# A change to a kernel

A Trainium2 kernel in Tile. Each change is traced through the code before it is run; then its result is given, and at the end why.

## The inputs

From the reference program:

~~~python
D_MODEL = 1024
BATCH = 1
SEQ = 512
DEPTH = 2
N_A_LAYERS = DEPTH // 2
N_B_LAYERS = DEPTH - N_A_LAYERS
N_DENSE_FFN = (DEPTH + 1) // 2
N_MOE_FFN = DEPTH // 2
S5_GROUP = 16
S5_GROUPS = D_MODEL // S5_GROUP
S5_STATE = 64
S5_DT_MIN = 1e-3
S5_DT_MAX = 1e-1
MLA_HEADS = 8
QK_NOPE = 128
QK_ROPE = 64
V_DIM = 128
Q_LORA = 256
KV_LORA = 128
ROPE_THETA = 10000.0
Q_BLOCK = 128
FFN_DIM = 2816
N_EXPERTS = 8
TOP_K = 2
EXPERT_DIM = 3584
ROUTE_BLOCK = 128
ALPHA = (2.0 * DEPTH) ** 0.25
BETA = (8.0 * DEPTH) ** -0.25
LN_EPS = 1e-5
RMS_EPS = 1e-6
kernel_name = 'yoco_s5_mla_moe_deepnorm'
~~~

The reference program's inputs, by name, type and shape:

~~~text
x: float32 [1, 512, 1024]
s5_lam_re: float32 [1, 64, 64]
s5_lam_im: float32 [1, 64, 64]
s5_log_step: float32 [1, 64]
s5_b_re: float32 [1, 64, 64, 16]
s5_b_im: float32 [1, 64, 64, 16]
s5_c_re: float32 [1, 64, 16, 64]
s5_c_im: float32 [1, 64, 16, 64]
s5_d: float32 [1, 1024]
s5_w_glu: float32 [1, 1024, 2048]
mla_q_w_a: float32 [1, 1024, 256]
mla_q_norm: float32 [1, 256]
mla_q_w_b: float32 [1, 256, 1536]
mla_o_w: float32 [1, 1024, 1024]
kv_w_a: float32 [1024, 192]
kv_norm: float32 [128]
kv_w_b: float32 [128, 2048]
ffn_w_in: float32 [1, 1024, 5632]
ffn_w_out: float32 [1, 2816, 1024]
moe_router: float32 [1, 1024, 8]
moe_w_in: float32 [1, 8, 1024, 7168]
moe_w_out: float32 [1, 8, 3584, 1024]
ln_g: float32 [2, 2, 1024]
ln_b: float32 [2, 2, 1024]
~~~

## The kernel

This version passes the check below. Parts that the changes do not touch are left out, as marked.

~~~python
import math
from contextlib import ExitStack
import concourse.bass as bass
import concourse.tile as tile
from concourse import mybir
F = mybir.dt.float32
R = mybir.dt.float32r
H = mybir.dt.float16
I32 = mybir.dt.int32
AF = mybir.ActivationFunctionType
OP = mybir.AluOpType
AX = mybir.AxisListType
D = 1024
KD = 8
SEQ = 512
TT = 4
G, NP, GC = 64, 64, 16
L = 8
NJ = SEQ // L
FFN = 2816
NF = FFN // 128
HEADS = 8
NE = 8
ED = 3584
# ... lines 25 to 42 stand in the diff
    def __init__(self, a, b):
        self.t = [a, b]
    def __getitem__(self, key):
        k = key[1]
        if isinstance(k, slice):
            return self.t[k.start // 4][(key[0], slice(k.start % 4, k.start % 4 + k.stop - k.start)) + key[2:]]
        return self.t[k // 4][(key[0], k % 4) + key[2:]]
class Stream:
    def __init__(self, k, chunks):
        self.k, self.chunks = k, chunks
        self.raw, self.out = {}, {}
        self.loaded = self.split = 0
# ... lines 55 to 63 left out
    def convert(self, upto, alloc=None, eng=None, scale=None):
        nc = self.k.nc
        eng = eng or nc.vector
# ... lines 67 to 92 left out
class Kernel:
    def __init__(self, tc, A, out, dev=None):
        self.tc, self.nc, self.A, self.out = tc, tc.nc, A, out
# ... lines 96 to 108 left out
    def consts(self):
# ... lines 110 to 112 left out
        nc.gpsimd.iota(jp, pattern=[[1, 128]], base=0, channel_multiplier=-1)
# ... lines 114 to 117 left out
        self.identh = p.tile([128, 128], H, name="identh")
        nc.vector.tensor_scalar(self.identh, jp, 0.0, None, op0=OP.is_equal)
        self.maskr = p.tile([128, 128], R, name="maskr")
        nc.vector.tensor_scalar(self.maskr, jp, 0.0, NEG, op0=OP.is_gt, op1=OP.mult)
        self.before = p.tile([128, 128], H, name="before")
        nc.vector.tensor_scalar(self.before, jp, 0.0, None, op0=OP.is_gt)
        self.ones = p.tile([128, 128], H, name="ones")
        nc.vector.memset(self.ones, 1.0)
        self.sm = self.pool("small", "left")
    def small(self, shape, name, dtype=F, bufs=4):
        return self.sm.tile(shape, dtype, name=name, tag=name, bufs=bufs)
    def rsqrt(self, vs, mul, add):
        V = self.nc.vector
        n = vs[0].shape[1]
        w = [(v, *(self.small([128, 4], "rs_" + c)[:, :n] for c in "hyt")) for v in vs]
        for v, h, y, t in w:
            V.tensor_scalar(h, v, -0.5 * mul, -0.5 * add, op0=OP.mult, op1=OP.add)
        for v, h, y, t in w:
            V.tensor_scalar(y.bitcast(I32), h.bitcast(I32), -0.5, RSQRT, op0=OP.mult, op1=OP.add)
        for _ in range(3):
            if n == 1:
                for v, h, y, t in w:
                    V.scalar_tensor_tensor(t, y, y, h, op0=OP.mult, op1=OP.mult)
            else:
                for v, h, y, t in w:
                    V.tensor_mul(t, y, y)
                for v, h, y, t in w:
                    V.tensor_mul(t, t, h)
            for v, h, y, t in w:
                V.scalar_tensor_tensor(y, t, 1.5, y, op0=OP.add, op1=OP.mult)
        return [y for v, h, y, t in w]
    def load_gb(self, layer, which, eng=None):
        g = self.gbp.tile([128, 2, D], F, name="gb", tag="gb", bufs=1)
# ... lines 151 to 153 left out
        self.gb = g
        self.junk = self.gbp.tile([128, D], mybir.dt.bfloat16, name="junk", tag="junk", bufs=1)
    def ln(self, x, sums):
# ... lines 157 to 160 left out
        self.ln_gb(x)
        yield
    def ln_sq(self, x, sums):
        nc = self.nc
        V = nc.vector
        nm = self.small([128, 1], "ln_nm")
        if sums.shape[1] == 2:
            V.tensor_scalar(nm, sums[:, 0:1], sums[:, 1:2], -1.0 / D, op0=OP.add, op1=OP.mult)
        else:
            V.tensor_reduce(nm, sums, axis=AX.X, op=OP.add)
            V.tensor_scalar(nm, nm, -1.0 / D, None, op0=OP.mult)
        ss = self.small([128, 1], "ln_ss")
        nc.scalar.activation(self.junk, x, AF.Square, bias=nm, accum_out=ss)
        return x, nm, ss
    def ln_norm(self, ms):
        nc = self.nc
        rs = self.rsqrt([ss for _, _, ss in ms], 1.0 / D, 1e-5)
        nbs = [self.small([128, 1], "ln_nb") for _ in ms]
        for (x, nm, ss), r, nb in zip(ms, rs, nbs):
            nc.vector.tensor_mul(nb, nm, r)
        for (x, nm, ss), r, nb in zip(ms, rs, nbs):
# ... lines 182 to 189 stand in the diff
        return self.ps.tile([128, 512], F, name=name, tag="ps", bufs=8)
    def transpose_tt(self, src, tt):
        nc = self.nc
        for hf in range(2):
            p = self.bank()
            for i in range(4):
                k = hf * 4 + i
                nc.tensor.transpose(p[:, i * 128:(i + 1) * 128], src[:, k * 128:(k + 1) * 128], self.ident)
            pv = p.rearrange("p (k t) -> p k t", k=4)
            hi = self.xh[:, hf * 4:hf * 4 + 4, tt * 128:(tt + 1) * 128]
            nc.scalar.activation(hi, pv, AF.Copy)
            nc.vector.tensor_sub(self.xl[:, hf * 4:hf * 4 + 4, tt * 128:(tt + 1) * 128], pv, hi.bitcast(F))
    def warm(self, n):
        p = self.bank("warm").rearrange("p (a b) -> p a b", a=4)
        for _ in range(n):
            self.nc.tensor.matmul(p, self.identr, self.identr[:, None].to_broadcast([128, 4, 128]), start=True, stop=True)
    def mm3(self, out, lh, ll, rh, rl, first, last, **kw):
        mm = self.nc.tensor.matmul
        mm(out, lh, rh, start=first, stop=False, **kw)
        mm(out, lh, rl, start=False, stop=False, **kw)
        mm(out, ll, rh, start=False, stop=last, **kw)
# ... lines 211 to 221 left out
    def glu_quarter(self, q, st, before=None):
        acc = [self.bank("glu") for _ in range(TT)]
# ... lines 224 to 232 left out
    def glu_last(self, st):
        ws = [st.out.pop(i) for i in (6, 7)]
        ln = []
        for tt in range(TT):
            acc = self.bank("glu")
# ... lines 238 to 263 left out
        nc.vector.scalar_tensor_tensor(x, x, ALPHA, sg, op0=OP.mult, op1=OP.add, accum_out=self.lsum[:, tt, q:q + 1])
# ... lines 265 to 302 left out
    def slot(self, name, dtype=R, low=False):
        shape = [128, 4096 if dtype == H else 2048]
        if low:
            return self.sl.tile(shape, dtype, name=name, tag="s8", bufs=2)
        return self.sp.tile(shape, dtype, name=name, tag="s8", bufs=9)
    def pair(self):
        return self.slot("wh"), self.slot("wl")
    def ffn_out(self, st):
        nchunk = NF // 2
        acc = [[self.bank() for _ in range(2)] for _ in range(TT)]
# ... lines 313 to 319 left out
        for tt in range(TT):
# ... lines 321 to 329 left out
    def residual(self, tt, acc):
        sums = self.small([128, 2], "res_s")
        for hf in range(2):
            x = self.X[:, tt, hf * 512:(hf + 1) * 512]
            self.nc.vector.scalar_tensor_tensor(x, x, ALPHA, acc[hf], op0=OP.mult, op1=OP.add,
                                                accum_out=sums[:, hf:hf + 1])
# ... lines 336 to 367 left out
        self.ch, self.cl = view(self.slot("ch")), view(self.slot("cl"))
# ... lines 369 to 384 left out
        ss = self.small([128, 2], "ss")
# ... lines 386 to 388 left out
        rs, = self.rsqrt([ss], 1.0, 1e-6)
# ... lines 390 to 419 left out
        q4, t2 = (r[:, i * 512:(i + 1) * 512].rearrange("p (h v n) -> p h v n", h=HEADS, v=2) for i in range(2))
# ... lines 421 to 435 left out
        for hf in range(2):
# ... lines 437 to 445 left out
        for tt in range(TT):
# ... lines 447 to 480 left out
        nm = self.small([128, 1], "sm_m")
# ... lines 482 to 511 left out
        ph, pl = (t.rearrange("p (k t) -> p k t", k=4) for t in self.pt)
# ... lines 513 to 523 left out
    def mla(self, st):
        nc = self.nc
        c0 = self.c_mla
        X = self.X
        ln = []
        for tt, acc in enumerate(self.ffn_out(st)):
# ... lines 530 to 595 left out
        for h in range(HEADS + 1):
            if h == HEADS:
                wq = wk = qk = self.qa = self.ch = self.cl = None
            for qb in range(TT):
                if h:
                    low = self.mla_pt(qb)
# ... lines 602 to 628 left out
        self.lg = None
        for tt in range(TT):
# ... lines 631 to 635 left out
            acc = [self.bank() for _ in range(2)]
# ... lines 637 to 658 left out
    def route_t(self, tt):
# ... lines 660 to 662 left out
        for hf in range(2):
# ... lines 664 to 668 left out
            if hf:
                nc.scalar.activation(xt[:, 4:8], pv, AF.Copy)
            else:
                nc.vector.tensor_copy(xt[:, 0:4], pv)
    def route_l(self, tt):
        nc = self.nc
        if self.lg is None:
            self.lg = self.bank("lg")
        lg = self.lg
        xt = self.x3t[:, tt % 2]
        for k in range(KD):
            nc.tensor.matmul(lg[:, tt * NE:(tt + 1) * NE], xt[:, k], self.wr[:, k], start=k == 0, stop=k == KD - 1)
    def route_x(self, tt):
        nc = self.nc
        x = self.X[:, tt]
        nc.scalar.activation(self.xfh[:, tt], x, AF.Copy, scale=XS)
        nc.vector.scalar_tensor_tensor(self.xfl[:, tt], x, XS, self.xfh[:, tt], op0=OP.mult, op1=OP.subtract)
    def route(self, lg):
        nc = self.nc
        p = self.rp
        V = nc.vector
        bc = lambda a, s: a.to_broadcast(s)
# ... lines 691 to 700 stand in the diff
        def t2(name, n=TT):
            return p.tile([128, n], F, name=name)
        ev = self.iof[:, :NE]
        em = p.tile([128, NE], F, name="em")
        V.tensor_scalar(em, ev, -64.0, None, op0=OP.add)
# ... lines 706 to 744 stand in the diff
        V.tensor_reduce(rk, gt, axis=AX.X, op=OP.add)
        rh = p.tile(s88, F, name="rh")
        V.tensor_tensor(rh, bc(rk[:, None, :], s88), bc(ev[:, :, None], s88), op=OP.is_equal)
        tmp = p.tile(s88, F, name="tmp88")
        V.tensor_mul(tmp, rh, bc(ev[:, None, :], s88))
        ordf = t2("ordf", NE)
        V.tensor_reduce(ordf, tmp, axis=AX.X, op=OP.add)
# ... lines 752 to 780 stand in the diff
            nc.scalar.activation(e, d, AF.Exp)
            g = [t2("g0"), t2("g1")]
# ... lines 783 to 822 stand in the diff
        n = min(512 // cap, 4)
        for part, x in enumerate((self.xfh, self.xfl)):
            for k0 in range(0, KD, n):
                k1 = min(k0 + n, KD)
                p = self.gbank()
                for k in range(k0, k1):
                    for tt in range(TT):
                        nc.tensor.matmul(p[:, (k - k0) * cap:(k - k0 + 1) * cap], x[:, tt, k * 128:(k + 1) * 128],
                                         sel[:, tt, :cap], start=tt == 0, stop=tt == TT - 1)
                pv = p[:, :(k1 - k0) * cap].rearrange("p (k s) -> p k s", s=cap)
                if share and (part + k0 // n) % 2:
                    nc.vector.tensor_copy(t[:, part, k0:k1], pv)
                else:
                    nc.scalar.activation(t[:, part, k0:k1], pv, AF.Copy)
# ... lines 837 to 849 stand in the diff
        nc = self.nc
        wi = self.A["moe_w_in"][0].rearrange("e (k p) (v f) -> p e k v f", p=128, v=2)
        wo = self.A["moe_w_out"][0].rearrange("e (f p) d -> p e f d", p=128)
        while self.nload < min(upto, 3 * NE * NCH):
            i, part = divmod(self.nload, 3)
            r, c = MOE[i]
            e = self.ereg[r]
            t = self.big.tile([128, 2048], F, name="mraw", tag="r8", bufs=6)
            if part < 2:
                nc.sync.dma_start(t.rearrange("p (k f) -> p k f", k=KD),
                                  wi[:, bass.ds(e, 1), :, part, c * CH:(c + 1) * CH].rearrange("p o k f -> p (o k) f"))
            else:
                nc.sync.dma_start(t.rearrange("p (f d) -> p f d", d=D),
                                  wo[:, bass.ds(e, 1), 2 * c:2 * c + 2].rearrange("p o f d -> p (o f) d"))
            self.mraw[i, part] = t
            self.nload += 1
    def moe_conv(self, i, part):
        nc = self.nc
        if i >= NE * NCH:
            return
        raw = self.mraw.pop((i, part))
# ... lines 871 to 877 left out
        nc.scalar.activation(hi, raw, AF.Copy, scale=WS)
# ... lines 879 to 884 left out
    def moe_in(self, i, ft):
        nc = self.nc
        r, c = MOE[i]
        cap = CAPS[r]
# ... lines 889 to 897 left out
        h = self.hp.tile([128, max(CAPS)], F, name="hf", tag="hf", bufs=3)[:, :cap]
# ... lines 899 to 904 left out
        self.mh[i, ft] = (hh, hl)
    def moe_out(self, i):
        r, c = MOE[i]
        cap = CAPS[r]
        woh, wol = self.mw.pop(i)[2:]
        direct = cap <= 128
# ... lines 911 to 914 left out
        for ft in range(2):
            hh, hl = self.mh.pop((i, ft))
            first, last = c == 0 and ft == 0, c == NCH - 1 and ft == 1
            if direct:
                for hf in range(2):
                    s = slice(ft * D + hf * 512, ft * D + (hf + 1) * 512)
                    self.mm3(y[:cap, hf], hh, hl, woh[:, s], wol[:, s], first, last)
                continue
            for dt in range(KD):
                b, o = divmod(dt, 3)
# ... lines 925 to 930 stand in the diff
        y = self.y.pop(r)
# ... lines 932 to 944 stand in the diff
        cap = CAPS[r]
        ys = self.ys.pop(r)
        for s0 in range(0, cap, 128):
            n = min(128, cap - s0)
            yr = self.hp.tile([128, D], F, name="yr", tag="yr", bufs=2)
            for hf in range(2):
                p = self.gbank()
# ... lines 952 to 992 stand in the diff
        for part in range(3):
            self.moe_conv(0, part)
            self.moe_lo()
# ... lines 996 to 1013 stand in the diff
                    work[p].pop(0)
                    done[p] -= 1
# ... lines 1016 to 1037 stand in the diff
                if c == NCH - 1 and r != LAST:
# ... lines 1039 to 1045 stand in the diff
        nc = self.nc
# ... lines 1047 to 1092 stand in the diff
    def general(self, flag):
        nc, tc = self.nc, self.tc
        V = nc.vector
        reg = nc.values_load(flag[0:1, 0:1], min_val=0, max_val=1,
                             skip_runtime_bounds_check_because="the result of a comparison")
        with tc.If(reg > 0):
            p = self.pool("general", "right")
            ps = self.pool("general_ps", None, space=bass.MemoryType.PSUM)
            xt = p.tile([128, KD, 512], F, name="gxt")
            acc = p.tile([128, TT, D], F, name="gacc")
            for tt in range(TT):
                for k in range(KD):
                    b = ps.tile([128, 512], F, name="gp", tag="gp", bufs=6)
                    nc.tensor.transpose(b[:, :128], self.X[:, tt, k * 128:(k + 1) * 128], self.ident)
                    V.tensor_copy(xt[:, k, tt * 128:(tt + 1) * 128], b[:, :128])
                V.tensor_scalar(acc[:, tt], self.X[:, tt], ALPHA, None, op0=OP.mult)
            for e in range(NE):
                wi = self.A["moe_w_in"][0, e].rearrange("(k p) (v f) -> p k v f", p=128, v=2)
                wo = self.A["moe_w_out"][0, e].rearrange("(f p) d -> p f d", p=128)
                with tc.For_i(0, ED // 128, 1) as f:
                    w = p.tile([128, KD, 2, 128], F, name="gw", tag="gw", bufs=1)
# ... lines 1114 to 1131 left out
            for tt in range(TT):
                sums = self.small([128, 1], "fin_s")
# ... lines 1134 to 1138 left out
    def s5_loads(self):
        nc = self.nc
        A = self.A
# ... lines 1142 to 1168 left out
    def s5_tile(self, name, shape=(128, 32), dtype=F):
        return self.r2.tile(list(shape), dtype, name="s5_" + name)
    def s5_params(self):
        nc = self.nc
        V = nc.vector
        T = self.s5_tile
# ... lines 1175 to 1177 left out
        ps = self.bank()
# ... lines 1179 to 1209 left out
        nc.scalar.activation(sh, th, AF.Sin, scale=0.5)
# ... lines 1211 to 1218 left out
        m1 = T("m1")
# ... lines 1220 to 1286 left out
    def cmul(self, eng, dst, x, cf, g0, g1, conj=False):
        n = x.shape[3]
        step = min(g1 - g0, 512 // n)
        cr = cf[:, 0, None, :, None]
        ci = cf[:, 2:4] if conj else cf[:, 1:3]
        nm = "s5_ctv" if eng is self.nc.vector else "s5_ctp"
# ... lines 1293 to 1303 left out
        return bass.AP(tensor=x.tensor, offset=x.offset + x.ap[1][0], ap=[x.ap[0], [-x.ap[1][0], 2]] + list(x.ap[2:]))
# ... lines 1305 to 1323 left out
    def s5_a(self, eng, h):
        A = self.wp.tile([128, 2, 16, L * GC], F, name="s5_A", tag="wf", bufs=2)
        at = lambda t0, t1: A[:, :, :, t0 * GC:t1 * GC]
# ... lines 1327 to 1333 left out
    def s5_in(self, h, A, E):
        nc = self.nc
        V = nc.vector
        S = self.S
# ... lines 1338 to 1348 left out
        for b in range(4):
            q = self.bank()
            for hh in range(2):
                at = nxt
                if 2 * b + hh < 7:
                    nxt = trans(b + hh, 1 - hh)
                for i in range(2):
                    g = (h * 16 + b * 4 + hh * 2 + i) * 2
                    for part in range(2):
                        o = ((hh * 2 + i) * 2 + part) * 64
                        for par in range(2):
                            rows = slice(par * 64, par * 64 + 64)
# ... lines 1361 to 1366 left out
        V = self.nc.vector
# ... lines 1368 to 1372 left out
        for part in range(2):
# ... lines 1374 to 1376 left out
        V = self.nc.vector
        hs = slice(h * 16, h * 16 + 16)
        dec = self.dec[:, hs].rearrange("p g j -> p (g j)")
        for part in range(2):
# ... lines 1381 to 1385 left out
    def s5_c(self):
        nc = self.nc
        for part in range(2):
            for hf in range(2):
# ... lines 1390 to 1394 left out
                for par in range(2):
                    rows = slice(par * 64, par * 64 + 64)
                    nc.scalar.activation(self.O[rows, part, hf * 16:hf * 16 + 16, 0:GC], pv[rows, :, par], AF.Copy,
                                         scale=-1.0 if part else 1.0)
# ... lines 1399 to 1403 left out
    def s5_dd(self):
        V = self.nc.vector
# ... lines 1406 to 1410 left out
        ps = self.bank()
# ... lines 1412 to 1418 left out
    def s5_bz(self, h):
        hs = slice(h * 16, h * 16 + 16)
        for par in range(2):
            rows = slice(par * 64, par * 64 + 64)
# ... lines 1423 to 1427 left out
    def s5_k(self, h):
        nc = self.nc
        mm = nc.tensor.matmul
        T = self.T[h]
        K = self.big.tile([128, 2, 4, 128], F, name="s5_K", tag="r8", bufs=6)
        for v in range(2):
            b = self.bank()
            for k in range(4):
# ... lines 1436 to 1439 left out
                own, late = ([[self.bz[:, part * 1024 + pr * 64 + sh:part * 1024 + pr * 64 + sh + 64]
# ... lines 1441 to 1456 left out
    def s5_y(self, dp):
# ... lines 1458 to 1460 left out
        T = self.T[dp // 2]
        halves = [slice(par * 64, par * 64 + 64) for par in range(2)]
        for i in range(2):
            dt = 2 * dp + i
            p = self.bank()
            for q in range(4):
                pr = dt * 4 + q
# ... lines 1468 to 1471 left out
                for part in range(2):
                    for par, rows in enumerate(halves):
                        mm(p[rows, c], self.S[rows, part, pr, 0:NJ], self.O[rows, part, pr], start=False,
                           stop=part == 1, tile_position=(par * 64, par * 64))
# ... lines 1476 to 1478 left out
    def s5_xt(self, h):
        for x, n in ((self.xh, "xh"), (self.xl, "xl")):
            x.t[h] = self.big.tile([128, 4, 512], R, name=n, tag="r8", bufs=6)
    def s5_act(self, dp):
        nc = self.nc
        y = self.ydt.pop(dp)
        for t0 in (0, 4):
            p = self.bank()
            for t in range(4):
                nc.tensor.transpose(p[:, t * 128:(t + 1) * 128], y[:, t0 + t].rearrange("j i q c -> j (i q c)"), self.ident)
            pv = p.rearrange("p (t r j) -> p r t j", t=4, r=2)
            hi, lo = (x[:, 2 * dp:2 * dp + 2].rearrange("p r (j t) -> p r t j", t=L)[:, :, t0:t0 + 4]
                      for x in (self.xh, self.xl))
            nc.scalar.activation(hi, pv, AF.Copy)
            nc.vector.tensor_sub(lo, pv, hi.bitcast(F))
    def run(self):
        nc, tc = self.nc, self.tc
# ... lines 1496 to 1502 stand in the diff
        if phases != "moe":
            V = nc.vector
            self.r1 = self.pool("s5_1", "right")
            self.U = self.r1.tile([128, G, NJ], F, name="s5_U")
            self.S = self.r1.tile([128, 2, 32, NJ], F, name="s5_S")
            self.O = self.r1.tile([128, 2, 32, L * GC], F, name="s5_O")
            self.r3 = self.pool("s5_3", "right")
            self.r2 = self.pool("s5_2", "right")
# ... lines 1511 to 1520 left out
            nc.scalar.activation(self.s5_t(0), self.ident[:, None, :].to_broadcast([128, 32, 128]), AF.Copy, scale=0.0)
# ... lines 1522 to 1556 left out
            self.X = self.pool("x", "left").tile([128, TT, D], F, name="X")
# ... lines 1558 to 1590 left out
        else:
            self.X = self.pool("x", "left").tile([128, TT, D], F, name="X")
            self.gbp = self.pool("gb", "left")
# ... lines 1594 to 1596 left out
            nc.gpsimd.dma_start(self.X, self.A["x3"].rearrange("(t p) d -> p t d", p=128))
            self.route_setup()
            self.lg = None
            for tt in range(TT):
                self.route_t(tt)
                self.route_l(tt)
                self.route_x(tt)
            self.x3t = None
            self.sp.release()
# ... lines 1606 to 1616 stand in the diff
        self.py = self.pool("psY", None, space=bass.MemoryType.PSUM)
        self.xep = self.pool("xe", "left")
        self.xe = {}
# ... lines 1620 to 1626 stand in the diff
        self.xep.release()
        self.py.release()
        self.pg.release()
        self.general(flag)
        self.close()
def body(tc, A, out, dev=None):
# ... lines 1633 to 1638 left out
def rope_table():
    import numpy as np
    inv = np.float32(10000.0) ** (-np.arange(0, 64, 2, dtype=np.float32) / np.float32(64))
    ang = np.arange(SEQ, dtype=np.float32)[:, None] * inv[None, :]
    return np.stack([np.cos(ang), -np.sin(ang), np.sin(ang)], axis=1).astype(np.float32)
# ... lines 1644 to 1658 left out
~~~

## The check

Each version is built for the chip and then run in the instruction-level simulator with its race detector on. The run must end, and the outputs must be finite and agree with the reference within bounds. A version can fail by a data race, a semaphore race, a deadlock, NaN or inf, wrong values, a read of memory that it has not written, or a refusal by the build. The simulator fills memory that was never written with NaN and refuses most reads of bytes that still belong to an earlier tile. Tile gives a tile its slot at its first write; tiles of one tag take their slots in the order in which the code first writes them, while other ready work may be reordered; a deadlock over slots is found when the kernel is built.

## Change 1, to the kernel above

~~~diff
--- before.py
+++ after.py
@@ -25,18 +25,22 @@
 CH = 256
 NCH = ED // CH
 CAPS = (168, 152, 144, 136, 132, 128, 124, 120)
-PLAN = ((4,), (0, 7), (1, 6), (2,), (3,), (5,))
-DUE = ((0, 7), (1, 6), (2, 3), (), (5,), ())
+PLAN = ((4,), (0, 7), (1, 6), (3,), (2, 5))
+DUE = ((0, 7), (1, 6), (3, 2), (5,), ())
 RANKS = [r for ph in PLAN for r in ph]
 LAST = RANKS[-1]
-BASES = {r: sum(CAPS[q] for q in RANKS[:i]) for i, r in enumerate(RANKS)} | {LAST: 0}
-SLOTS = sum(CAPS) - CAPS[LAST]
-MOE = [(r, c) for ph in PLAN for c in range(NCH) for r in ph]
+TAIL = 10
+WAIT = 4
+LNE = 608
+STEPS = [s.split() for s in "S0,m0 S1,Q0 m1,Q1,S2,m2 r0,e0 Q2,S3,m3 e1,Q3,,r2 n2 n3".split(",")]
+MOE = [rc for ph in PLAN for rc in sorted(((r, c) for c in range(NCH) for r in ph),
+       key=lambda rc: ((rc[1] + 0.5) * (1 - TAIL / NCH if ph == PLAN[-1] and rc[0] != LAST else 1), -rc[1]))]
 ALPHA = math.sqrt(2.0)
 NEG = -1.0e30
 WS = 1024.0
 XS = 16.0
 HS = 16.0
+GS = 16384.0
 LNS = 608
 RSQRT = 519526879.0
 class Halves:
@@ -182,8 +186,8 @@
             nc.scalar.activation(x, x, AF.Identity, scale=r, bias=nb)
     def ln_gb(self, x, cut=LNS):
         nc = self.nc
-        g, b = self.gb[:, 0], self.gb[:, 1]
-        for eng, c in ((nc.vector, slice(0, cut)), (nc.gpsimd, slice(cut, D))):
+        g, b = self.gb[:x.shape[0], 0], self.gb[:x.shape[0], 1]
+        for eng, c in ((nc.vector, slice(0, cut)), (nc.gpsimd, slice(cut, D)))[cut == 0:]:
             eng.tensor_mul(x[:, c], x[:, c], g[:, c])
             eng.tensor_add(x[:, c], x[:, c], b[:, c])
     def bank(self, name="ps"):
@@ -691,10 +695,9 @@
         self.iof = p.tile([128, 256], F, name="iof")
         nc.gpsimd.iota(self.iof, pattern=[[1, 256]], base=0, channel_multiplier=0,
                        allow_small_or_imprecise_dtypes=True)
-        self.capb = p.tile([128, 2, NE], F, name="capb")
+        self.capb = p.tile([128, NE], F, name="capb")
         for r in range(NE):
-            V.memset(self.capb[:, 0, r:r + 1], float(CAPS[r]))
-            V.memset(self.capb[:, 1, r:r + 1], float(BASES[r]))
+            V.memset(self.capb[:, r:r + 1], float(CAPS[r]))
         s3 = [128, TT, NE]
         def t3(name):
             return p.tile(s3, F, name=name)
@@ -706,39 +709,27 @@
         emb = bc(em[:, None, :], s3)
         lt = t3("lt")
         V.tensor_copy(lt, lg[:, :TT * NE].rearrange("p (t e) -> p t e", t=TT))
-        m, oh = [], []
-        cur = lt
-        for i in range(2):
-            mi = t2(f"m{i}")
-            V.tensor_reduce(mi, cur, axis=AX.X, op=OP.max)
-            eq = t3(f"eq{i}")
-            V.tensor_tensor(eq, cur, bc(mi[:, :, None], s3), op=OP.is_equal)
-            V.tensor_mul(eq, eq, emb)
-            ix = t2(f"ix{i}")
-            V.tensor_reduce(ix, eq, axis=AX.X, op=OP.min)
-            o = t3(f"oh{i}")
-            V.tensor_tensor(o, emb, bc(ix[:, :, None], s3), op=OP.is_equal)
-            m.append(mi)
-            oh.append(o)
-            if i == 0:
-                cur = t3("l2")
-                V.scalar_tensor_tensor(cur, o, -3.0e38, lt, op0=OP.mult, op1=OP.add)
+        m0, m1, l2 = t2("f0"), t2("f1"), t3("l2")
         M = p.tile(s3, H, name="M")
-        V.tensor_add(M, oh[0], oh[1])
+        V.tensor_reduce(m0, lt, axis=AX.X, op=OP.max)
+        V.tensor_tensor(l2, lt, bc(m0[:, :, None], s3), op=OP.is_equal)
+        V.scalar_tensor_tensor(l2, l2, -3.0e38, lt, op0=OP.mult, op1=OP.add)
+        V.tensor_reduce(m1, l2, axis=AX.X, op=OP.max)
+        V.tensor_tensor(M, lt, bc(m1[:, :, None], s3), op=OP.is_ge)
         mc = p.tile([128, TT + 1, NE], H, name="mc")
-        V.memset(mc[:, 0], 0.0)
-        for tt in range(TT):
-            V.tensor_add(mc[:, tt + 1], mc[:, tt], M[:, tt])
+        with nc.allow_low_precision("small integers"):
+            V.tensor_reduce(mc[:, TT], M.rearrange("p t e -> p e t"), axis=AX.X, op=OP.add)
         pc = self.bank()
         nc.tensor.matmul(pc[:, 0:NE], self.ones, mc[:, TT], start=True, stop=True)
+        V.memset(mc[:, 0], 0.0)
+        for tt in range(TT - 1):
+            V.tensor_add(mc[:, tt + 1], mc[:, tt], M[:, tt])
         pp = self.bank()
         nc.tensor.matmul(pp[:, :TT * NE], self.before, M.rearrange("p t e -> p (t e)"), start=True, stop=False)
         nc.tensor.matmul(pp[:, :TT * NE], self.ones, mc[:, 0:TT].rearrange("p t e -> p (t e)"), start=False, stop=True)
         s88 = [128, NE, NE]
-        cnt = t2("cnt", NE)
-        V.tensor_copy(cnt, pc[:, :NE])
         key = t2("key", NE)
-        V.scalar_tensor_tensor(key, cnt, 8.0, ev, op0=OP.mult, op1=OP.subtract)
+        V.scalar_tensor_tensor(key, pc[:, :NE], 8.0, ev, op0=OP.mult, op1=OP.subtract)
         gt = p.tile(s88, F, name="gt")
         V.tensor_tensor(gt, bc(key[:, None, :], s88), bc(key[:, :, None], s88), op=OP.is_gt)
         rk = t2("rk", NE)
@@ -752,29 +743,56 @@
         self.order = p.tile([128, NE], I32, name="order")
         V.tensor_copy(self.order, ordf)
         pm = t3("pm")
-        pos = t3("pos")
-        V.tensor_copy(pos, pp[:, :TT * NE].rearrange("p (t e) -> p t e", t=TT))
-        V.scalar_tensor_tensor(pm, pos, 1.0, M, op0=OP.add, op1=OP.mult)
+        V.scalar_tensor_tensor(pm, pp[:, :TT * NE].rearrange("p (t e) -> p t e", t=TT), 1.0, M, op0=OP.add, op1=OP.mult)
         self.pr = p.tile([128, TT, NE], F, name="pr")
-        s4 = [128, NE, NE]
-        for tt in range(TT):
-            t4 = p.tile(s4, F, name="t4", tag="t4", bufs=2)
-            V.tensor_mul(t4, rh, bc(pm[:, tt, None, :], s4))
-            V.tensor_reduce(self.pr[:, tt], t4, axis=AX.X, op=OP.add)
+        s4 = [128, TT, NE, NE]
+        t4 = p.tile(s4, F, name="t4")
+        V.tensor_mul(t4, bc(rh[:, None], s4), bc(pm[:, :, None, :], s4))
+        V.tensor_reduce(self.pr, t4, axis=AX.X, op=OP.add)
+        cnt = t2("cnt", NE)
+        def keep():
+            V.tensor_copy(cnt, pc[:, :NE])
         def late():
             tmp2 = p.tile(s88, F, name="tmp88b")
             V.tensor_mul(tmp2, rh, bc(cnt[:, None, :], s88))
             cr = t2("cr", NE)
             V.tensor_reduce(cr, tmp2, axis=AX.X, op=OP.add)
-            V.tensor_tensor(cr, cr, self.capb[:, 0], op=OP.is_gt)
+            V.tensor_tensor(cr, cr, self.capb, op=OP.is_gt)
             self.over = t2("over", 1)
             V.tensor_reduce(self.over, cr, axis=AX.X, op=OP.add)
-            V.tensor_mul(tmp2, rh, bc(self.capb[:, 1, :, None], s88))
-            be = t2("be", NE)
-            V.tensor_reduce(be, tmp2.rearrange("p r e -> p e r"), axis=AX.X, op=OP.add)
-            row = t3("row")
-            V.tensor_tensor(row, pos, bc(be[:, None, :], s3), op=OP.add)
-            V.tensor_scalar(row, row, float(SLOTS - 1), None, op0=OP.min)
+            two = t2("two", 1)
+            V.tensor_reduce(two, mc[:, TT], axis=AX.X, op=OP.add)
+            V.tensor_scalar(two, two, float(2 * TT), None, op0=OP.is_gt)
+            V.tensor_add(self.over, self.over, two)
+            cl = t2("cl", 1)
+            V.tensor_reduce(cl, tmp2[:, LAST], axis=AX.X, op=OP.add)
+            V.tensor_scalar(two, cl, 1.0, None, op0=OP.is_lt)
+            V.tensor_add(self.over, self.over, two)
+            self.empty = p.tile([128, CAPS[LAST]], H, name="empty")
+            V.tensor_scalar(self.empty, self.iof[:, :CAPS[LAST]], cl, None, op0=OP.is_ge)
+            self.first = t2("first")
+            V.tensor_scalar(self.first, self.pr[:, :, LAST], 1.0, None, op0=OP.is_equal)
+            self.at = p.tile([128, 2 * NE], I32, name="at")
+            self.gs = p.tile([128, 2 * NE], F, name="gs")
+            yield
+            m, oh = [], []
+            cur = lt
+            for i in range(2):
+                mi = t2(f"m{i}")
+                V.tensor_reduce(mi, cur, axis=AX.X, op=OP.max)
+                eq = t3(f"eq{i}")
+                V.tensor_tensor(eq, cur, bc(mi[:, :, None], s3), op=OP.is_equal)
+                V.tensor_mul(eq, eq, emb)
+                ix = t2(f"ix{i}")
+                V.tensor_reduce(ix, eq, axis=AX.X, op=OP.min)
+                o = t3(f"oh{i}")
+                V.tensor_tensor(o, emb, bc(ix[:, :, None], s3), op=OP.is_equal)
+                m.append(mi)
+                oh.append(o)
+                yield
+                if i == 0:
+                    cur = t3("lb")
+                    V.scalar_tensor_tensor(cur, o, -3.0e38, lt, op0=OP.mult, op1=OP.add)
             d = t2("gd")
             V.tensor_sub(d, m[1], m[0])
             e = t2("ge")
@@ -783,40 +801,65 @@
             V.tensor_scalar(g[1], e, 1.0, None, op0=OP.add)
             V.reciprocal(g[0], g[1])
             V.tensor_mul(g[1], e, g[0])
-            self.gate = []
-            self.rows = []
-            t = t3("trow")
-            rf = t2("rf")
-            own = t2("own")
-            rl = bc(rh[:, LAST, None, :], s3)
-            for i in range(2):
-                V.tensor_mul(t, oh[i], rl)
-                V.tensor_reduce(own, t, axis=AX.X, op=OP.add)
-                V.tensor_scalar(own, own, -1.0, 1.0, op0=OP.mult, op1=OP.add)
-                gi = t2(f"gi{i}")
-                V.tensor_mul(gi, g[i], own)
-                self.gate.append(gi)
-                V.tensor_mul(t, oh[i], row)
-                V.tensor_reduce(rf, t, axis=AX.X, op=OP.add)
-                V.tensor_mul(rf, rf, own)
-                ri = p.tile([128, TT], I32, name=f"ri{i}")
-                V.tensor_copy(ri, rf)
-                self.rows.append(ri)
+            yield
+            t = t3("tg")
             self.G = t3("Gd")
             V.tensor_mul(self.G, oh[0], bc(g[0][:, :, None], s3))
             V.tensor_mul(t, oh[1], bc(g[1][:, :, None], s3))
             V.tensor_add(self.G, self.G, t)
-            V.tensor_mul(t, self.G, rl)
-            self.glast = t2("glast")
-            V.tensor_reduce(self.glast, t, axis=AX.X, op=OP.add)
-        return late
+            aux = self.aux = p.tile([128, TT, NE, 5], H, name="aux")
+            nc.gpsimd.iota(aux[:, :, :, 0], pattern=[[128, TT], [0, NE]], base=0, channel_multiplier=1,
+                           allow_small_or_imprecise_dtypes=True)
+            V.memset(aux[:, :, :, 1], 1.0)
+            V.tensor_mul(t4, bc(rh[:, None], s4), bc(self.G[:, :, None, :], s4))
+            V.tensor_reduce(t, t4, axis=AX.X, op=OP.add)
+            V.tensor_scalar(t, t, GS / ALPHA, None, op0=OP.mult)
+            yield
+            for c in range(2, 5):
+                V.tensor_copy(aux[:, :, :, c], t)
+                if c < 4:
+                    V.tensor_sub(t, t, aux[:, :, :, c])
+            free = p.tile([128, 2], F, name="free")
+            nc.gpsimd.iota(free[:, 0:1], pattern=[[1, 1]], base=SEQ, channel_multiplier=1,
+                           allow_small_or_imprecise_dtypes=True)
+            V.tensor_scalar(free[:, 1:2], free[:, 0:1], -1.0, None, op0=OP.mult)
+            yield
+            self.free = free
+        return keep, late
+    def where(self, r):
+        nc = self.nc
+        V = nc.vector
+        cap = CAPS[r]
+        sel = self.hp.tile([128, TT, max(CAPS)], H, name="selw", tag="selw", bufs=1)
+        for tt in range(TT):
+            self.one_hot(nc.gpsimd, r, tt, sel)
+        yield
+        wt = self.hp.tile([128, 3], F, name="wt", tag="wt", bufs=2)
+        for s0 in range(0, cap, 128):
+            n = min(128, cap - s0)
+            ps = self.gbank()
+            for tt in range(TT):
+                nc.tensor.matmul(ps[:n, :5], sel[:, tt, s0:s0 + n], self.aux[:, tt, r], start=tt == 0, stop=tt == TT - 1)
+            j = 2 * r + (s0 > 0)
+            w = wt[:n]
+            V.tensor_scalar(w[:, 0:1], ps[:n, 1:2], self.free[:n, 1:2], self.free[:n, 0:1], op0=OP.mult, op1=OP.add)
+            V.tensor_add(w[:, 1:2], w[:, 0:1], ps[:n, 0:1])
+            V.tensor_reduce(w[:, 2:3], ps[:n, 2:5], axis=AX.X, op=OP.add)
+            V.tensor_copy(self.at[:n, j:j + 1], w[:, 1:2])
+            V.tensor_scalar(self.gs[:n, j:j + 1], w[:, 2:3], (ALPHA if r == LAST else 1.0) / (GS * WS * HS), None, op0=OP.mult)
+        yield
+    def one_hot(self, eng, r, tt, sel):
+        cap = CAPS[r]
+        eng.tensor_scalar(sel[:, tt, :cap], self.iof[:, 1:cap + 1], self.pr[:, tt, r:r + 1], None, op0=OP.is_equal)
+        if r == LAST:
+            self.nc.vector.scalar_tensor_tensor(sel[:, tt, :cap], self.empty, self.first[:, tt:tt + 1], sel[:, tt, :cap],
+                                                op0=OP.mult, op1=OP.add)
     def dispatch(self, r, share=False):
         nc = self.nc
         cap = CAPS[r]
         sel = self.hp.tile([128, TT, max(CAPS)], H, name="sel", tag="sel", bufs=2)
         for tt in range(TT):
-            nc.vector.tensor_scalar(sel[:, tt, :cap], self.iof[:, 1:cap + 1], self.pr[:, tt, r:r + 1], None,
-                                    op0=OP.is_equal)
+            self.one_hot(nc.vector, r, tt, sel)
         yield
         t = self.xep.tile([128, 2 * KD * max(CAPS)], H, name="xe", tag="xe", bufs=4)[:, :2 * KD * cap]
         t = t.rearrange("p (a k s) -> p a k s", a=2, k=KD)
@@ -837,13 +880,6 @@
                 if k1 == KD and part:
                     self.xe[r] = (t[:, 0], t[:, 1])
                 yield
-        if r == LAST:
-            p = self.gbank()
-            for tt in range(TT):
-                nc.tensor.matmul(p[:cap, tt * 128:(tt + 1) * 128], sel[:, tt, :cap], self.identh, start=True, stop=True)
-            self.selt = self.hp.tile([128, 512], R, name="selt")
-            nc.scalar.activation(self.selt[:cap], p[:cap], AF.Copy)
-            yield
     def gbank(self):
         return self.pg.tile([128, 512], F, name="gu", tag="gu", bufs=3)
     def moe_load(self, upto):
@@ -925,6 +961,11 @@
                 s = slice(ft * D + dt * 128, ft * D + (dt + 1) * 128)
                 self.mm3(y[:, b, o * cap:(o + 1) * cap], woh[:, s], wol[:, s], hh, hl, first and o == 0, last,
                          skip_group_check=True)
+    def moe_add(self, r, s0, yr):
+        n = min(128, CAPS[r] - s0)
+        j = 2 * r + (s0 > 0)
+        self.nc.gpsimd.indirect_dma_start(out=self.XD, out_offset=bass.IndirectOffsetOnAxis(ap=self.at[:n, j:j + 1], axis=0),
+                                          in_=yr[:n], in_offset=None, compute_op=OP.add)
     def moe_y(self, r):
         nc = self.nc
         cap = CAPS[r]
@@ -932,13 +973,14 @@
         if cap <= 128:
             yr = self.hp.tile([128, D], F, name="yr", tag="yr", bufs=2)
             for hf in range(2):
-                nc.scalar.activation(yr[:cap, hf * 512:(hf + 1) * 512], y[:cap, hf], AF.Copy, scale=1.0 / (WS * HS))
-            nc.gpsimd.dma_start(self.Y[BASES[r]:BASES[r] + cap], yr[:cap])
+                nc.scalar.activation(yr[:cap, hf * 512:(hf + 1) * 512], y[:cap, hf], AF.Identity,
+                                     scale=self.gs[:cap, 2 * r:2 * r + 1])
+            self.moe_add(r, 0, yr)
             return
         ys = self.hp.tile([128, 3, 512], F, name="ys", tag="ys", bufs=1)
         for b in range(3):
             n = (2 if b == 2 else 3) * cap
-            nc.scalar.activation(ys[:, b, :n], y[:, b, :n], AF.Copy, scale=1.0 / (WS * HS))
+            nc.scalar.activation(ys[:, b, :n], y[:, b, :n], AF.Copy)
         self.ys[r] = ys
     def moe_rows(self, r):
         nc = self.nc
@@ -952,41 +994,64 @@
                 for i in range(4):
                     b, o = divmod(hf * 4 + i, 3)
                     nc.tensor.transpose(p[:n, i * 128:(i + 1) * 128], ys[:, b, o * cap + s0:o * cap + s0 + n], self.ident)
-                nc.scalar.activation(yr[:n, hf * 512:(hf + 1) * 512], p[:n], AF.Copy)
+                j = 2 * r + (s0 > 0)
+                nc.scalar.activation(yr[:n, hf * 512:(hf + 1) * 512], p[:n], AF.Identity, scale=self.gs[:n, j:j + 1])
                 if hf:
-                    row = BASES[r] + s0
-                    nc.gpsimd.dma_start(self.Y[row:row + n], yr[:n])
+                    self.moe_add(r, s0, yr)
                 yield
     def moe_sum(self):
         nc = self.nc
-        self.acc = [self.slot("acc", F, low=True).rearrange("p (t d) -> p t d", t=2) for _ in range(2)]
-        self.acc = [a[:, t] for a in self.acc for t in range(2)]
+        V = nc.vector
+        cap = CAPS[LAST]
+        acc = [self.slot("acc", F, low=True).rearrange("p (t d) -> p t d", t=2) for _ in range(2)]
+        acc = [a[:, t] for a in acc for t in range(2)]
         for tt in range(TT):
-            nc.gpsimd.tensor_scalar(self.acc[tt], self.X[:, tt], ALPHA, None, op0=OP.mult)
+            nc.gpsimd.dma_start(acc[tt], self.XD[tt * 128:(tt + 1) * 128])
+        v = self.va = self.xep.tile([128, KD * max(CAPS)], F, name="va", tag="xe", bufs=4)[:cap, :D]
+        nc.gpsimd.indirect_dma_start(out=v, out_offset=None, in_=self.XD,
+                                     in_offset=bass.IndirectOffsetOnAxis(ap=self.at[:cap, 2 * LAST:2 * LAST + 1], axis=0))
+        nc.gpsimd.tensor_scalar(v, v, ALPHA, None, op0=OP.mult)
+        sums, nm, ss, nb, sc = (self.hp.tile([128, TT], F, name="sum_" + n) for n in "abcde")
+        self.sums = ss
+        for _ in range(WAIT):
             yield
-        yg = []
-        def add():
-            tt, i, y = yg.pop(0)
-            nc.vector.scalar_tensor_tensor(self.acc[tt], y, self.gate[i][:, tt:tt + 1], self.acc[tt], op0=OP.mult,
-                                           op1=OP.add)
-        for tt in range(TT):
-            for i in range(2):
-                if len(yg) == 2:
-                    add()
-                    yield
-                y = self.hp.tile([128, D], F, name="yr", tag="yr", bufs=2)
-                nc.gpsimd.indirect_dma_start(out=y, out_offset=None, in_=self.Y,
-                                             in_offset=bass.IndirectOffsetOnAxis(ap=self.rows[i][:, tt:tt + 1], axis=0))
-                yg.append((tt, i, y))
-        for _ in range(2):
+        def norm(tt, cut):
+            if cut:
+                nc.scalar.activation(acc[tt], acc[tt], AF.Identity, scale=sc[:, tt:tt + 1], bias=nb[:, tt:tt + 1])
+            else:
+                nc.gpsimd.tensor_scalar(acc[tt], acc[tt], sc[:, tt:tt + 1], nb[:, tt:tt + 1], op0=OP.mult, op1=OP.add)
+        def end(tt, cut):
+            self.ln_gb(acc[tt], cut)
+            nc.sync.dma_start(self.out[0, tt * 128:(tt + 1) * 128], acc[tt])
+        def first(tt):
+            nc.scalar.activation(self.junk, acc[tt], AF.Identity, accum_out=sums[:, tt:tt + 1])
+        def mean(tt):
+            nc.gpsimd.tensor_scalar(nm[:, tt:tt + 1], sums[:, tt:tt + 1], -ALPHA / D, None, op0=OP.mult)
+        def second(tt):
+            nc.scalar.activation(self.junk, acc[tt], AF.Square, scale=ALPHA, bias=nm[:, tt:tt + 1],
+                                 accum_out=ss[:, tt:tt + 1])
+        def root(t0):
+            c = slice(t0, t0 + 2)
+            rs, = self.rsqrt([ss[:, c]], 1.0 / D, 1e-5)
+            V.tensor_mul(nb[:, c], nm[:, c], rs)
+            V.tensor_scalar(sc[:, c], rs, ALPHA, None, op0=OP.mult)
+        def early(tt):
+            norm(tt, 0)
+            end(tt, 0)
+        self.ends = [lambda: end(2, LNE), lambda: end(3, LNE)]
+        for step in STEPS:
+            for f, tt in step:
+                {"S": first, "m": mean, "Q": second, "r": root, "e": early, "n": lambda t: norm(t, 1)}[f](int(tt))
             yield
-            add()
-        yield
     def moe(self, late):
+        nc = self.nc
         tot = len(MOE)
         self.mraw, self.mw, self.mh, self.ys, self.mlo, self.y = {}, {}, {}, {}, [], {}
         self.nload = 0
         self.moe_load(6)
+        for tt in range(TT):
+            nc.gpsimd.dma_start(self.XD[tt * 128:(tt + 1) * 128], self.X[:, tt])
+        nc.gpsimd.dma_start(self.XD[SEQ:], self.X[:, 0])
         for r in PLAN[0]:
             for _ in self.dispatch(r, True):
                 pass
@@ -996,18 +1061,25 @@
         self.moe_conv(1, 0)
         work = [[g for r in due for g in [self.dispatch(r)]] for due in DUE]
         work[-1].append(self.moe_sum())
-        pieces = [sum(1 + 2 * -(-KD // min(512 // CAPS[r], 4)) + (r == LAST) for r in due) for due in DUE]
-        pieces[-1] = 13
+        pieces = [sum(1 + 2 * -(-KD // min(512 // CAPS[r], 4)) for r in due) for due in DUE]
+        pieces[-1] = 21
+        others = max(i for i in range(tot) if MOE[i][0] != LAST)
         phase = [p for p, ph in enumerate(PLAN) for _ in range(NCH * len(ph))]
         steps = [2 * (NCH * len(ph) - 1) for ph in PLAN]
         done = [0] * len(PLAN)
         at = [0] * len(PLAN)
         rows = []
-        def fill(i):
-            if rows and next(rows[0], True) is True:
-                rows.pop(0)
+        def fill(i, ft):
             p = phase[min(i, tot - 1)]
+            for _ in range(2 if i > others else ft):
+                if rows and next(rows[0], True) is True:
+                    rows.pop(0)
             at[p] += 1
+            if p == len(PLAN) - 1 and (rows or i <= others + 1):
+                at[p] -= 1
+                return
+            if p == len(PLAN) - 1:
+                steps[p] = pieces[p]
             while work[p] and done[p] * steps[p] < pieces[p] * at[p]:
                 done[p] += 1
                 if next(work[p][0], True) is True:
@@ -1016,22 +1088,23 @@
             if p == len(DUE) - 2 and not any(work[:-1]):
                 self.xfh = self.xfl = None
         for i in range(tot + 1):
-            if i == 2 * NCH:
-                late()
+            if i == NCH:
+                rows.append(late())
+                rows.append(self.where(RANKS[0]))
             if i < tot:
                 self.moe_conv(i + 1, 1)
                 self.moe_lo()
                 self.moe_in(i, 0)
                 self.moe_conv(i + 1, 2)
                 self.moe_lo()
-                fill(i)
+                fill(i, 0)
                 self.moe_in(i, 1)
                 self.moe_conv(i + 2, 0)
                 self.moe_lo()
                 if MOE[i][1] == NCH - 1:
                     del self.xe[MOE[i][0]]
             if i < tot:
-                fill(i)
+                fill(i, 1)
             if i > 0:
                 self.moe_out(i - 1)
                 r, c = MOE[i - 1]
@@ -1039,7 +1112,9 @@
                     self.moe_y(r)
                     if r in self.ys:
                         rows.append(self.moe_rows(r))
-        for w in work:
+                    if r == RANKS[0]:
+                        rows += [self.where(q) for q in RANKS[1:]]
+        for w in [rows] + work:
             for g in w:
                 list(g)
     def finish(self):
@@ -1047,46 +1122,34 @@
         V = nc.vector
         p = self.hp
         cap = CAPS[LAST]
-        bad = p.tile([128, TT + 1], H, name="bad")
-        V.tensor_copy(bad[:, TT:], self.over)
+        bad = p.tile([128, TT + 2], H, name="bad")
+        V.memset(bad, 0.0)
         y = self.y.pop(LAST)
-        yh, yl = (p.tile([128, D], R, name=n, tag="yr", bufs=2).rearrange("p (v d) -> p v d", v=2) for n in ("yh", "yl"))
+        v = self.va
+        sums = self.small([128, 2], "res_s")[:cap]
         for hf in range(2):
-            nc.scalar.activation(yh[:cap, hf], y[:cap, hf], AF.Copy, scale=1.0 / (WS * HS))
-            V.scalar_tensor_tensor(yl[:cap, hf], y[:cap, hf], 1.0 / (WS * HS), yh[:cap, hf].bitcast(F), op0=OP.mult,
-                                   op1=OP.subtract)
-        m = []
-        def add(tt):
-            sums = self.small([128, 2], "res_s")
-            for hf in range(2):
-                b = self.gbank()
-                for i, part in enumerate((yh, yl)):
-                    nc.tensor.matmul(b, self.selt[:cap, tt * 128:(tt + 1) * 128], part[:cap, hf], start=i == 0, stop=i == 1)
-                a = self.acc[tt][:, hf * 512:(hf + 1) * 512]
-                V.scalar_tensor_tensor(a, b, self.glast[:, tt:tt + 1], a, op0=OP.mult, op1=OP.add,
-                                       accum_out=sums[:, hf:hf + 1])
-            m.append(self.ln_sq(self.acc[tt], sums))
-        def end(tt, cut):
-            self.ln_gb(self.acc[tt], cut)
-            nc.sync.dma_start(self.out[0, tt * 128:(tt + 1) * 128], self.acc[tt])
-        add(0)
-        add(1)
-        add(2)
-        self.ln_norm(m[0:2])
-        add(3)
-        end(0, 480)
-        end(1, 480)
-        self.ln_norm(m[2:4])
-        end(2, 480)
-        end(3, LNS)
-        for tt in range(TT):
-            ok = self.small([128, 1], "ok")
-            V.tensor_scalar(ok, m[tt][2], 3.0e38, None, op0=OP.is_lt)
-            V.tensor_scalar(bad[:, tt:tt + 1], ok, -1.0, 1.0, op0=OP.mult, op1=OP.add)
+            c = slice(hf * 512, (hf + 1) * 512)
+            V.scalar_tensor_tensor(v[:, c], y[:cap, hf], self.gs[:cap, 2 * LAST:2 * LAST + 1], v[:, c], op0=OP.mult, op1=OP.add,
+                                   accum_out=sums[:, hf:hf + 1])
+        m = self.ln_sq(v, sums)
+        self.ends[0]()
+        self.ln_norm([m])
+        self.ends[1]()
+        self.ln_gb(v)
+        nc.gpsimd.indirect_dma_start(out=self.out.rearrange("b s d -> (b s) d"),
+                                     out_offset=bass.IndirectOffsetOnAxis(ap=self.at[:cap, 2 * LAST:2 * LAST + 1], axis=0), in_=v, in_offset=None)
+        def check(c, ss):
+            n = ss.shape[0]
+            ok = self.small([128, TT], "ok")[:n, :ss.shape[1]]
+            V.tensor_scalar(ok, ss, 3.0e38, None, op0=OP.is_lt)
+            V.tensor_scalar(bad[:n, c], ok, -1.0, 1.0, op0=OP.mult, op1=OP.add)
+        V.tensor_copy(bad[:, TT + 1:], self.over)
+        check(slice(0, TT), self.sums)
+        check(slice(TT, TT + 1), m[2])
         ps = self.gbank()
-        nc.tensor.matmul(ps[:, :TT + 1], self.ones, bad, start=True, stop=True)
+        nc.tensor.matmul(ps[:, :TT + 2], self.ones, bad, start=True, stop=True)
         nb = p.tile([128, 1], F, name="nb")
-        V.tensor_reduce(nb, ps[:, :TT + 1], axis=AX.X, op=OP.add)
+        V.tensor_reduce(nb, ps[:, :TT + 2], axis=AX.X, op=OP.add)
         flag = self.rp.tile([128, 1], I32, name="flag")
         V.tensor_scalar(flag, nb, 0.0, None, op0=OP.is_gt)
         return flag
@@ -1496,7 +1559,7 @@
         phases = self.dev.get("phases", "all")
         self.consts()
         dram = self.pool("scratch", None, space=bass.MemoryType.DRAM)
-        self.Y = dram.tile([SLOTS, D], F, name="Y")
+        self.XD = dram.tile([SEQ + 128, D], F, name="XD")
         psA = self.ps = self.pool("psA", None, space=bass.MemoryType.PSUM)
         self.wp = self.pool("w", "right")
         self.big = self.pool("big", "left")
@@ -1606,11 +1669,12 @@
         if phases == "dense":
             return self.close()
         self.rp = self.pool("route", "left")
-        late = self.route(self.lg)
+        keep, late = self.route(self.lg)
         self.load_gb(1, 1)
         self.ereg = [nc.values_load(self.order[0:1, r:r + 1], engines=[mybir.EngineType.SP], min_val=0, max_val=NE - 1,
                                     skip_runtime_bounds_check_because="a sum of at most one index under 8")
                      for r in range(NE)]
+        keep()
         psA.release()
         self.hp = self.pool("moe_h", "right")
         self.pg = self.pool("psG", None, space=bass.MemoryType.PSUM)
@@ -1620,7 +1684,7 @@
         self.op = self.pool("moe_out", "left")
         self.moe(late)
         flag = self.finish()
-        self.acc = None
+        self.va = None
         self.hp.release()
         self.sl.release()
         self.op.release()
~~~

### Trace

1. Hunks in order.
- Constants: PLAN has five phases, RANKS = 4,0,7,1,6,3,2,5, LAST = 5 (cap 128); TAIL, WAIT, STEPS, GS; MOE reordered.
- `ln_gb`: row slice, VectorE dropped at cut 0.
- `capb` becomes [128, NE].
- `route`: M from `is_ge`; `pc`, `pp` read directly from PSUM; `t4` whole; `keep`; `late` a generator making `empty`, `first`, `at`, `gs`, `aux`, `free`.
- New `where` (tags selw, wt, gu), `one_hot`; `selt` removed.
- `moe_add`: scatter-add into XD; `moe_y`, `moe_rows` scale by `gs`.
- `moe_sum`: reads XD, `va` in tag xe, LayerNorm by STEPS.
- `moe`: XD filled, `fill` rewritten.
- `finish`: LayerNorm of `v`, scatter to `out`.
- `run`: XD [640, D], `keep()` before `psA.release()`.

2. Last-phase order. Rank 2 keys are (c+0.5)·4/14, up to 3.857; rank 5 keys are c+0.5. Rank 5 chunks 0..3 interleave (the tie at 0.5 does not arise: 0.429, 0.714). tot = 112, the phase starts at 14+28+28+14 = 84, rank 2's last chunk is at 84+17 = 101 = `others`. Both `xe[2]` and `xe[5]` must exist at i=84. DUE[2] = (3,2) runs in phase 2, DUE[3] = (5,) in phase 3: pieces[3] = 1+2·2 = 5 over steps 26, finished inside that phase.

3. Who writes `empty` and `first` before `dispatch(5)`? `late()` joins `rows` at i=14. `fill` advances rows `ft` times, so once per i. `late` has six yields and is popped at i=20; its first segment, at i=14, writes both. `dispatch(5)` runs at i≥70. Ordered.

4. Is `gs` written in code order before its readers? `where` takes three `next` calls.
- `moe_y(4)` at i=14: cap 132 > 128, so it takes the `ys` path, which does not read `gs`.
- Queue: late (14-20), where(4) (21-23), moe_rows(4) (four yields plus pop, 24-28), then where 0 (29-31), 7 (32-34), 1 (35-37), 6 (38-40), 3 (41-43), 2 (44-46), 5 (47-49).
- Phase 1 spans 14..41. The key sort is stable with equal keys, so rank 0's last chunk is 40 and rank 7's is 41. `moe_y(7)` at i=42 reads `gs[:120, 14]`, written at i=33.
- `moe_y(6)` at i=70 reads a column written at i=39.
Every read follows its write.

5. Tag `ys` has bufs=1. `moe_rows(4)` ends at i=28, before `moe_y(0)` at i=41. `moe_rows(0)` queues behind the `where` generators and runs 50-54, before `moe_y(1)` at i=69. `moe_y(3)` at 84 has rows 85-89; `moe_y(2)` comes at i=102. Each `ys` is read out before the next is written. Tag `yr` (bufs=2) slots are freed by the DMA that follows each write.

6. Tag xe, bufs=4. Phase 2 holds ranks 1 and 6 and adds 3 and 2: four. Phase 3 holds 3, 2 and adds 5. `va` is written at the tail with only rank 5 live. Its size is 8·168·4 = 5376 B, equal to 2·8·168·2, and D = 1024 ≤ 1344 columns. Tag gu in `where` is written and read within one segment, so no bank is held across a yield.

7. Tail timing. `moe_y(2)` at the end of i=102 queues `moe_rows(2)`. With i > 101 each `fill` advances two: i=103 first fill two yields, second fill two yields, i=104 first fill pops. From there `moe_sum` gets one piece per fill: fills of i=104..111 give 16. It has 4 + 10 yields: the STEPS string splits on spaces per comma group, giving groups "S0","m0 S1","Q0 m1","Q1","S2","m2 r0","e0 Q2","S3","m3 e1","Q3","","r2 n2 n3": 12 groups, not 10. So 16 yields, all consumed; the closing `list(g)` drains any rest. All seven `moe_add` ranks are emitted before XD is read. Order of dependences: `r0` follows Q0, Q1; `r2` follows Q2, Q3; each Q follows its m. Sound.

8. XD is a pool tile in DRAM, written in rows 0..511 from X and 512..639 from `X[:, 0]`, so nothing unwritten is read. `at` = occupied ? token : 512+p, from `w0 = occ·(−free)+free`, `w1 = w0 + idx`. Indices are unique per DMA as the Trainium skill, DMA: Bandwidth & Descriptors, requires. Token numbers up to 511 are exact in fp16. The same page says two DMAs on one queue are not ordered; the indirect accesses name the whole `self.XD`, a tracked tile, so successive adds and reads carry dependences. Empty slots have `gs` = 0 and finite y. Accumulate is issued from GpSimd, as required.

9. Rank 5 empty slots: `one_hot` adds `empty·first`, so each empty slot copies the first token: occ = 1, same index, same gate. The final scatter then has repeated indices, with identical rows; one writer lands with the same data. Values hold. The Trainium skill does not say whether the simulator refuses repeats.

10. Arithmetic. XD = x + Σ g·y/ALPHA; `gs` = (g·GS/ALPHA)/(GS·WS·HS). The largest aux value is 16384/1.414 = 11585, inside fp16. `second` squares ALPHA·acc + nm; `norm` uses sc = rs·ALPHA, nb = nm·rs. For LAST, `gs` regains ALPHA and `v` was multiplied by ALPHA. Consistent.

11. Writes to `out`. `end` stores rows on `nc.sync`; `finish` scatters over them on `nc.gpsimd` with `out=self.out.rearrange(...)`. `self.out` is the external output, not a pool tile. For tiles 2 and 3 the stores are issued just before the scatter, from another queue; no data dependence through SBUF links `acc` stores to `v`. Ordering rests on write-after-write tracking of `out`. `general` also rewrites `out`, but inside an `If`, so it shows nothing. The printed lines contain no manual edge. This stays open as a possible race; no printed line makes it certain.

12. Partition counts in `finish`. cap = 128, so `v`, `sums`, `nm`, `junk` all span 128 rows. `bad` is set to zero first; `self.sums` is written in all four columns by Q0..Q3. `rsqrt` with n=2 fits its [128,4] tiles. `rs_*` tags have four slots, one use live at a time.

13. Operand legality.
- `where`: each VectorE op has at most one PSUM tensor input. `ps[:n, :5]` against `aux[:, tt, r]`, fp16 at an offset of 80·tt + 10·r bytes, element aligned. The odd moving width of 5 in fp16: the Trainium skill does not say.
- The two pointer scalars `free` share fp32. GpSimd `one_hot`, `mean`, `norm` touch SBUF only.
- The fp16 reduction into `mc[:, TT]` is wrapped in `allow_low_precision`. `two` reduces fp16 into fp32. Matmul outputs are fp32.
- `V.tensor_add(w[:, 1:2], ...)` is fp32; `at` is an fp32 to int32 copy of exact integers.
- `keep()` reads `pc` before the pool is released; `late` reads only SBUF. `mc` rows 0..3 are written after the `pc` matmul and before the `pp` matmul, different bytes from row 4.

14. PSUM. Ranks 2 and 5 now overlap as 0/7 and 1/6 did: one wide, one direct. The `y` allocation is left out. At i=84 rank 3's `y` is freed by `moe_y(3)` right after its last `moe_out`, before `moe_out(84)`. SBUF growth is `selw` 1344 B, `t4` and `aux` under 1.5 KiB, less `selt` 2 KiB; small.

15. Weighing. No fault is certain on the printed lines: generator order, slots and arithmetic all close. Open items rank as the `out` write-after-write between sync stores and the scatter (possible race), then a builder refusal of the indirect forms. The riskiest new access that closes is the XD read after the scatter-adds, closed by `if p == len(PLAN) - 1 and (rows or i <= others + 1)` together with tile tracking. The forecast is a pass, with moderate confidence.

Verdict before the run: it passes the check (chance of passing: 60 in 100).

### Result

The version passed the check.

## Why change 1 passed

A near version was refused by the build:

~~~text
ValueError: I-14707: Engine Pool is invalid for TensorScalarPtr instruction. Must be DVE. A scalar_tensor_tensor runs only on the Vector engine (DVE), and the compiler refuses the program. Use nc.vector.scalar_tensor_tensor
  line 1086, in moe: fill(i, 1)
  line 1054, in fill: if rows and next(rows[0], True) is True:
  line 827, in where: self.one_hot(nc.gpsimd, r, tt, sel)
  line 846, in one_hot: V.scalar_tensor_tensor(sel[:, tt, :cap], self.empty, self.first[:, tt:tt + 1], sel[:, tt, :cap],
~~~

From that version to this one (the hunks that bear on the fault; 7 others are left out):

~~~diff
--- before.py
+++ after.py
@@ -823,27 +831,28 @@
         V = nc.vector
         cap = CAPS[r]
-        sel = self.hp.tile([128, TT, max(CAPS)], F, name="sel32", tag="sel32", bufs=1)
+        sel = self.hp.tile([128, TT, max(CAPS)], H, name="selw", tag="selw", bufs=1)
         for tt in range(TT):
             self.one_hot(nc.gpsimd, r, tt, sel)
         yield
-        atf = self.hp.tile([128, 2], F, name="atf", tag="atf", bufs=2)
+        wt = self.hp.tile([128, 3], F, name="wt", tag="wt", bufs=2)
         for s0 in range(0, cap, 128):
             n = min(128, cap - s0)
             ps = self.gbank()
             for tt in range(TT):
-                nc.tensor.matmul(ps[:n, :NE + 2], sel[:, tt, s0:s0 + n], self.aux[:, tt], start=tt == 0, stop=tt == TT - 1)
+                nc.tensor.matmul(ps[:n, :5], sel[:, tt, s0:s0 + n], self.aux[:, tt, r], start=tt == 0, stop=tt == TT - 1)
             j = 2 * r + (s0 > 0)
-            at, gs = self.at[:n, j:j + 1], self.gs[:n, j:j + 1]
-            V.tensor_scalar(atf[:n, 0:1], ps[:n, 1:2], self.free[:n, 1:2], self.free[:n, 0:1], op0=OP.mult, op1=OP.add)
-            V.tensor_add(atf[:n, 1:2], atf[:n, 0:1], ps[:n, 0:1])
-            V.tensor_copy(at, atf[:n, 1:2])
-            V.tensor_scalar(gs, ps[:n, 2 + r:3 + r], 1.0 / (WS * HS * (1.0 if r == LAST else ALPHA)), None, op0=OP.mult)
+            w = wt[:n]
+            V.tensor_scalar(w[:, 0:1], ps[:n, 1:2], self.free[:n, 1:2], self.free[:n, 0:1], op0=OP.mult, op1=OP.add)
+            V.tensor_add(w[:, 1:2], w[:, 0:1], ps[:n, 0:1])
+            V.tensor_reduce(w[:, 2:3], ps[:n, 2:5], axis=AX.X, op=OP.add)
+            V.tensor_copy(self.at[:n, j:j + 1], w[:, 1:2])
+            V.tensor_scalar(self.gs[:n, j:j + 1], w[:, 2:3], (ALPHA if r == LAST else 1.0) / (GS * WS * HS), None, op0=OP.mult)
         yield
-    def one_hot(self, V, r, tt, sel):
+    def one_hot(self, eng, r, tt, sel):
         cap = CAPS[r]
-        V.tensor_scalar(sel[:, tt, :cap], self.iof[:, 1:cap + 1], self.pr[:, tt, r:r + 1], None, op0=OP.is_equal)
+        eng.tensor_scalar(sel[:, tt, :cap], self.iof[:, 1:cap + 1], self.pr[:, tt, r:r + 1], None, op0=OP.is_equal)
         if r == LAST:
-            V.scalar_tensor_tensor(sel[:, tt, :cap], self.empty, self.first[:, tt:tt + 1], sel[:, tt, :cap],
-                                   op0=OP.mult, op1=OP.add)
+            self.nc.vector.scalar_tensor_tensor(sel[:, tt, :cap], self.empty, self.first[:, tt:tt + 1], sel[:, tt, :cap],
+                                                op0=OP.mult, op1=OP.add)
     def dispatch(self, r, share=False):
         nc = self.nc
~~~

The spot at which the near version failed is `one_hot`, which has two callers on different engines: `dispatch` passes `nc.vector`, `where` passes `nc.gpsimd`. For `r == LAST` it adds `self.empty` times `self.first` into `sel` with a `scalar_tensor_tensor`.

In the near version the engine argument was named `V` and served both instructions. `self.one_hot(nc.gpsimd, r, tt, sel)` from `where` therefore put that instruction on Pool, reached through `fill(i, 1)` once the generator for rank 5 came up. The build refused I-14707: "Engine Pool is invalid for TensorScalarPtr instruction. Must be DVE."

The rule comes from the message: a `scalar_tensor_tensor` runs only on the Vector engine.

This version names the argument `eng`, uses it only for `eng.tensor_scalar(...)`, and pins the second instruction with `self.nc.vector.scalar_tensor_tensor(...)`. The GpSimd write and the Vector read of `sel` touch a pool tile, so Tile orders them. The kernel before the change had no `where` and built `sel` with `nc.vector.tensor_scalar` alone.

The final scatter repeats an index for every empty slot of rank 5. The Trainium skill, DMA: Bandwidth & Descriptors, asks for unique indices and says one writer's data lands on trn2; the rows are built to be equal. On a chip: not run.

The trace in hindsight. Step 7 rightly places every `moe_add` before the read of `XD`, and the orders in steps 3 and 4 hold, but no step named the line on which the near version failed. The engine of the `scalar_tensor_tensor` went unchecked; step 13 tested GpSimd for memory only.

Step 2: "Both `xe[2]` and `xe[5]` must exist at i=84" is false for `xe[5]`; rank 5's first chunk has key 0.5, sorts after two chunks of rank 2 and comes at i=86. Step 4's "Every read follows its write" is true: each `moe_rows(r)` also reads `gs` and stands behind `where(r)` in `rows`. Step 7: "It has 4 + 10 yields" is false; 4 + 12 = 16, corrected in place. Step 8: "Empty slots have `gs` = 0" is false for rank 5, whose empty slots carry the first token's gate, as step 9 says. Its "Indices are unique per DMA" holds for the `moe_add` scatters only; rank 5's column of `at` repeats the first token's index in each empty slot.

Step 14 rested on the left-out `y` allocation. The pass settles, for the check only, the writes to `out` and, as far as rank 5 had empty slots in the run, the repeated indices.

To carry over. When a helper takes its engine as an argument and gains a GpSimd caller, check every instruction in it, including branches taken for one rank only: `scalar_tensor_tensor` must stay on the Vector engine.
